# A change to a kernel

A Trainium2 kernel in Tile. Each change is traced through the code before it is run; then its result is given, and at the end why.

## The inputs

From the reference program:

~~~python
D_MODEL = 1024
BATCH = 1
SEQ = 512
DEPTH = 1
CHUNK = 64
LEFT_CHUNKS = 8
BAND = LEFT_CHUNKS + 1
EPS = 1e-5
D_FF = 2816
SSD_HEADS = 16
SSD_HEAD_DIM = 64
SSD_INNER = SSD_HEADS * SSD_HEAD_DIM
SSD_GROUPS = 2
SSD_STATE = 128
CONV_WIDTH = 4
CONV_DIM = SSD_INNER + 2 * SSD_GROUPS * SSD_STATE
ATT_HEADS = 8
ATT_HEAD_DIM = 64
ATT_INNER = ATT_HEADS * ATT_HEAD_DIM
MAX_REL = 256
MIX_WIDTH = SSD_INNER + ATT_INNER
PROJ_DIM = SSD_INNER + CONV_DIM + SSD_HEADS + 3 * ATT_INNER
kernel_name = "hybrid_ssd_chunkattn_macaron_block"
_drawn_inputs = setup_inputs
def setup_inputs(seed: int = 0) -> dict:
    key = jax.random.key(seed)
    ks = jax.random.split(key, 24)
    def nrm(k, shape, scale):
        return jax.random.normal(k, shape, jnp.float32) * scale
    def gain(k, n):
        return 1.0 + nrm(k, (DEPTH, n), 0.02)
    u = jax.random.uniform(ks[10], (DEPTH, SSD_HEADS), jnp.float32)
    dt0 = jnp.exp(u * (np.log(0.1) - np.log(0.001)) + np.log(0.001))
    dt_bias = dt0 + jnp.log(-jnp.expm1(-dt0))
    a_log = jnp.log(jax.random.uniform(ks[11], (DEPTH, SSD_HEADS), jnp.float32, 1.0, 16.0))
    return {
        "x": nrm(ks[0], (BATCH, SEQ, D_MODEL), 1.0),
        "ffn1_norm": gain(ks[1], D_MODEL),
        "ffn1_w_gate": nrm(ks[2], (DEPTH, D_MODEL, D_FF), D_MODEL ** -0.5),
        "ffn1_w_up": nrm(ks[3], (DEPTH, D_MODEL, D_FF), D_MODEL ** -0.5),
        "ffn1_w_down": nrm(ks[4], (DEPTH, D_FF, D_MODEL), D_FF ** -0.5),
        "mix_norm": gain(ks[5], D_MODEL),
        "w_in": nrm(ks[6], (DEPTH, D_MODEL, PROJ_DIM), D_MODEL ** -0.5),
        "conv_w": nrm(ks[7], (DEPTH, CONV_WIDTH, CONV_DIM), CONV_WIDTH ** -0.5),
        "conv_b": nrm(ks[8], (DEPTH, CONV_DIM), 0.02),
        "dt_bias": dt_bias,
        "a_log": a_log,
        "d_skip": 1.0 + nrm(ks[12], (DEPTH, SSD_HEADS), 0.1),
        "ssd_norm": gain(ks[13], SSD_INNER),
        "rel_bias": nrm(ks[14], (DEPTH, ATT_HEADS, 2 * MAX_REL + 1), 0.1),
        "w_out": nrm(ks[15], (DEPTH, MIX_WIDTH, D_MODEL), MIX_WIDTH ** -0.5),
        "ffn2_norm": gain(ks[16], D_MODEL),
        "ffn2_w_gate": nrm(ks[17], (DEPTH, D_MODEL, D_FF), D_MODEL ** -0.5),
        "ffn2_w_up": nrm(ks[18], (DEPTH, D_MODEL, D_FF), D_MODEL ** -0.5),
        "ffn2_w_down": nrm(ks[19], (DEPTH, D_FF, D_MODEL), D_FF ** -0.5),
        "final_norm": 1.0 + nrm(ks[20], (D_MODEL,), 0.02),
    }
def setup_inputs(seed=0):
    import zlib
    import numpy as np
    out = dict(_drawn_inputs(seed))
    spreads = {}
    factors = {'ffn1_norm': 5.128,
     'mix_norm': 2.827,
     'conv_b': 13.781,
     'ssd_norm': 25.174,
     'rel_bias': 24.893,
     'ffn2_norm': 22.628,
     'final_norm': 25.744,
     'd_skip': 36.316}
    for name, (base, spread) in spreads.items():
        noise = np.random.default_rng([zlib.crc32(name.encode()), seed]).standard_normal(out[name].shape)
        drawn = base * np.exp(spread * noise) if base else spread * noise
        out[name] = __import__('jax').numpy.asarray(drawn.astype(out[name].dtype))
    for name, factor in factors.items():
        out[name] = (out[name] * factor).astype(out[name].dtype)
    return out
~~~

## The kernel

This version passes the check below. Parts that the changes do not touch are left out, as marked.

~~~python
from contextlib import ExitStack
import concourse.bass as bass
import concourse.tile as tile
from concourse import mybir
from concourse._compat import with_exitstack
from concourse.masks import make_identity
F32 = mybir.dt.float32
F32R = mybir.dt.float32r
I32 = mybir.dt.int32
AF = mybir.ActivationFunctionType
ALU = mybir.AluOpType
P = 128
SEQ = 512
D = 1024
KD = D // P
DFF = 2816
NF = DFF // P
EPS = 1e-5
# ... lines 19 to 21 left out
NC = SEQ // P
# ... lines 23 to 26 left out
C_F1, C_MIX, C_F2, C_FIN, C_SSD = 0, 8, 16, 24, 32
C_CW, C_CB, C_DS, C_DTB, C_AL = 40, 88, 100, 108, 124
NPAR = 140
@with_exitstack
def hybrid_block(ctx: ExitStack, tc, xT, par, wgu1, wd1, win, wdt, wv, wo, rbt, wgu2, wd2, out):
    nc = tc.nc
    V, S, G, T = nc.vector, nc.scalar, nc.gpsimd, nc.tensor
    pool = ctx.enter_context(tc.tile_pool(name="sb", bufs=1))
    psp = ctx.enter_context(tc.tile_pool(name="ps", bufs=1, space=bass.MemoryType.PSUM))
    uid = [0]
    def sb(tag, shape, dt=F32, bufs=1):
        uid[0] += 1
        return pool.tile(shape, dt, tag=tag, name=f"{tag}_{uid[0]}", bufs=bufs)
    def mmps():
        uid[0] += 1
        return psp.tile([P, SEQ], F32, tag="mm", name=f"mm_{uid[0]}", bufs=3)
    def aux():
        uid[0] += 1
        return psp.tile([P, SEQ], F32, tag="aux", name=f"aux_{uid[0]}", bufs=5)
    def f(ap):
        return ap.bitcast(F32)
    pt = sb("par", [P, NPAR])
    x = sb("x", [P, KD, SEQ])
    S.dma_start(out=pt, in_=par)
    ones = sb("ones", [P, P])
    G.memset(ones, 1.0)
    ident = sb("ident", [P, P])
    make_identity(nc, ident)
    warm = aux()
    for n in range(10):
        T.matmul(warm[:, 0:P], lhsT=ones, rhs=ones, start=True, stop=True)
    onesr = sb("onesr", [P, P], F32R)
    S.copy(out=onesr, in_=ones)
    dtw = sb("dtw", [P, KD, 16])
    tri = sb("tri", [P, P])
    cst = sb("s48", [P, 3, P], F32R)
# ... lines 63 to 69 stand in the diff
    onf = sb("fs", [P, 2, P], bufs=2)
    G.memset(onf, 0.0)
# ... lines 72 to 77 stand in the diff
        lo = sb("wlo", list(src.shape), F32R, bufs=4)
        V.tensor_tensor(out=lo, in0=src, in1=f(hi), op=ALU.subtract)
# ... lines 80 to 107 stand in the diff
    def add_squares(acc, src, first):
        if first:
            S.activation(out=acc, in_=src, func=AF.Square)
        else:
            sq = sb("fh", [P, SEQ], bufs=2)
            S.activation(out=sq, in_=src, func=AF.Square)
            V.tensor_tensor(out=acc, in0=acc, in1=sq, op=ALU.add)
    def rsqrt_tiny(v, n):
        t = sb("rq_t", [P, n], I32)
        V.tensor_scalar(out=t, in0=v.bitcast(I32), scalar1=1, scalar2=None, op0=ALU.logical_shift_right)
        y = sb("rq_y", [P, n], I32)
        V.tensor_scalar(out=y, in0=t, scalar1=-1.0, scalar2=float(0x5F3759DF), op0=ALU.mult, op1=ALU.add)
        yf = y.bitcast(F32)
        for i in range(3):
# ... lines 122 to 126 left out
            V.scalar_tensor_tensor(out=y2, in0=r, scalar=1.5, in1=yf, op0=ALU.add, op1=ALU.mult)
            yf = y2
        return yf
    def rstd_rows(ps, m, n):
        v = sb("rq_v", [P, m])
        V.tensor_scalar(out=v, in0=ps[:, 0:m], scalar1=1.0 / n, scalar2=EPS, op0=ALU.mult, op1=ALU.add)
        return rsqrt_tiny(v, m)
    def rstd_begin(acc, n):
        ps = aux()
        for t in range(NC):
            T.matmul(ps[:, t:t + 1], lhsT=acc[:, t * P:(t + 1) * P], rhs=ones[:, 0:1], start=True, stop=True)
        r = rstd_rows(ps, NC, n)
        return diag_parts(r, NC, sb("s51", [P, NC, P], F32R), sb("acc", [P, NC, P], F32R)), r
    def diag_parts(r, n, dh, dl):
        W3 = [P, n, P]
        rh = sb("rq_h", [P, n], F32R)
        V.tensor_copy(out=rh, in_=r)
        rl = sb("rq_t", [P, n])
        V.tensor_tensor(out=rl, in0=r, in1=f(rh), op=ALU.subtract)
        for d, c in ((dh, f(rh)), (dl, rl)):
            V.tensor_tensor(out=d, in0=ident.unsqueeze(1).broadcast_to(W3), in1=c.unsqueeze(2).broadcast_to(W3),
                            op=ALU.mult)
        return dh, dl
    def spread(ps, dg):
        for n, d in enumerate(dg):
            T.matmul(ps, lhsT=onesr, rhs=d.rearrange("p a b -> p (a b)"), start=(n == 0), stop=(n == 1))
    def rstd_end(dg):
        pb = aux()
        spread(pb, dg)
# ... lines 156 to 216 stand in the diff
        i -= (i - 22) % 2 if i < 30 else (i - 36) % 4
        if i not in wide or wide[i][0] != dt:
            wide[i] = dt, sb(f"s{i}", [P, n, SEQ], dt)
        return wide[i][1]
    def slot(i, shape=None, dt=F32R):
        if 22 <= i < 30 or 36 <= i < 44:
            t = wide_tile(i, dt)[:, (i - 22) % 2 if i < 30 else (i - 36) % 4]
            if shape:
                t = t[:, 0:shape[1] * shape[2]].rearrange("p (a b) -> p a b", a=shape[1])
            return t
        return sb(f"s{i}", shape or [P, SEQ], dt)
# ... lines 228 to 237 stand in the diff
            for j in range(2):
# ... lines 239 to 250 stand in the diff
    G.memset(f(dw0), 0.0)
    def norm1():
        acc = sb("acc", [P, SEQ])
        for k in range(KD):
            add_squares(acc, x[:, k], k == 0)
        dg, _ = rstd_begin(acc, D)
        S.copy(out=dw[:, :, 0:16], in_=dtw)
        S.copy(out=dw0[:, :, 0:16], in_=dtw)
        V.tensor_tensor(out=dw[:, :, 16:32], in0=dtw, in1=f(dw[:, :, 0:16]), op=ALU.subtract)
        return dg
    x2, accs = [], []
    def after1(o):
        if o == 0:
            x2.extend(xw_tiles())
            accs.append(sb("acc", [P, SEQ]))
# ... lines 266 to 272 stand in the diff
    for g in range(2):
        order += [BT + g, CT + g] + [XT + 4 * g + i for i in range(4)]
    for t in FILL1 + FILL2:
        order += ['v'] if t == 'v' else [ZT + int(t[1])] if t[0] == 'z' else [QT + int(t[1]), KT + int(t[1])]
    for t in order:
        if t == 'v':
            for i in range(4):
                ws.add(wv[:, 2 * i:2 * i + 2, :], 2, SEQ)
        else:
            ws.add(win[t], KD, P)
    for o in range(KD):
        ws.add(wo[o, :, 0:8, :], 8, P)
    for o in range(0, KD, 2):
        ws.add(wo[o:o + 2, :, 8:12, :].rearrange("o p k c -> p o k c"), 2, 4 * P)
    def proj_gen(ah, al, done):
        ps = mmps()
        for k in range(KD):
            if k % 4 == 0:
                wh, wl = ws.get()
            mm3(ps, wh[:, k % 4], wl[:, k % 4], ah[k], al[k], k == 0, k == KD - 1)
            if k % 2 == 1 and k < KD - 1:
                yield
# ... lines 295 to 301 stand in the diff
            return pt[:, C_CW + 12 * j + ci:C_CW + 12 * j + ci + 1]
        S.activation(out=y, in_=u, func=AF.Identity, scale=cw(3), bias=pt[:, C_CB + ci:C_CB + ci + 1])
        for j in (2, 1, 0):
            d = 3 - j
            V.scalar_tensor_tensor(out=y[:, d:SEQ], in0=u[:, 0:SEQ - d], scalar=cw(j), in1=y[:, d:SEQ],
                                   op0=ALU.mult, op1=ALU.add)
        S.activation(out=dst, in_=y, func=AF.Silu)
    bf, cf, btk, cbm = [], [], [], []
    def bc(g):
        tiles = [slot(8 + 4 * g + i, None, F32) for i in range(2)]
        gens = [proj_gen(xh, xl, lambda ps, i=i: conv(8 + 2 * i + g, tiles[i], ps)) for i in range(2)]
        for i in (0, 0, 0, 1, 1, 1, 0, 1):
            next(gens[i], None)
            yield
        bf.append(tiles[0])
        cf.append(tiles[1])
    def bc_products(g):
        pa = aux()
        for c in range(NC - 1):
            T.transpose(out=pa[:, c * P:(c + 1) * P], in_=bf[g][:, c * P:(c + 1) * P], identity=ident)
        th = slot(10 + 4 * g, [P, NC - 1, P], F32)
        S.copy(out=th.rearrange("p c n -> p (c n)"), in_=pa[:, 0:384])
        btk.append(th)
        pa = aux()
        for c in range(NC):
            cs = slice(c * P, (c + 1) * P)
            T.matmul(pa[:, cs], lhsT=bf[g][:, cs], rhs=cf[g][:, cs], start=True, stop=True)
        t = slot(11 + 4 * g, [P, NC, P], F32)
        V.tensor_tensor(out=t, in0=pa.rearrange("p (c l) -> p c l", c=NC),
                        in1=tri.unsqueeze(1).broadcast_to([P, NC, P]), op=ALU.mult)
# ... lines 332 to 338 stand in the diff
        V.tensor_tensor(out=Y[i], in0=Y[i], in1=z, op=ALU.mult)
        add_squares(acc3, Y[i], i == 0)
    prev = [None, None]
    def ssd_decay(st):
        g, c = st["g"], st["c"]
        st["r"] = []
        for q in range(2):
            h0 = 8 * g + 4 * q
            for src, tag in ((dah, "fu"), (dal, "fh")):
                r = sb(tag, [P, 4, P], F32R, bufs=2)
                G.tensor_tensor(out=r, in0=f(src[:, c, h0:h0 + 4]).unsqueeze(2).broadcast_to([P, 4, P]),
                                in1=tri.unsqueeze(1).broadcast_to([P, 4, P]), op=ALU.mult)
                st["r"].append(r)
    def ssd_in(st):
        g, c = st["g"], st["c"]
        cs = slice(c * P, (c + 1) * P)
        heads = slice(8 * g, 8 * g + 8)
        pa = aux()
        for j in range(4):
            T.transpose(out=pa[:, j * P:(j + 1) * P], in_=Y[4 * g + j][:, cs], identity=ident)
        xd = slot(36 + c % 2, None, F32)
        V.tensor_tensor(out=xd.rearrange("p (h d) -> p h d", h=8), in0=pa.rearrange("p (h d) -> p h d", h=8),
                        in1=dt[:, c, heads].unsqueeze(2).broadcast_to([P, 8, HD]), op=ALU.mult)
        st["xd"] = xd
        for j in range(4):
            i = 4 * g + j
            S.activation(out=Y[i][:, cs], in_=Y[i][:, cs], func=AF.Copy, scale=pt[:, C_DS + i:C_DS + i + 1])
    def ssd_mask(st):
        g, c = st["g"], st["c"]
        heads = slice(8 * g, 8 * g + 8)
        st["m"] = []
        for q in range(2):
            h0 = 8 * g + 4 * q
            pg = aux()
# ... lines 373 to 400 left out
    def ssd_out(st):
        g, c, xd = st["g"], st["c"], st["xd"]
        cs = slice(c * P, (c + 1) * P)
        if c > 0:
# ... lines 405 to 409 left out
            V.tensor_tensor(out=yo, in0=pyo, in1=st["ee"], op=ALU.mult)
        py = aux()
        for h in range(8):
            T.matmul(py[HD * (h % 2):HD * (h % 2) + HD, (h // 2) * P:(h // 2 + 1) * P],
                     lhsT=xd[:, h * HD:(h + 1) * HD], rhs=st["m"][h // 4][:, (h % 4) * P:(h % 4 + 1) * P],
                     start=True, stop=True)
        for j in range(4):
            i = 4 * g + j
            V.tensor_tensor(out=Y[i][:, cs], in0=Y[i][:, cs], in1=py[:, j * P:(j + 1) * P], op=ALU.add)
            if c > 0:
                V.tensor_tensor(out=Y[i][:, cs], in0=Y[i][:, cs], in1=yo[:, j * P:(j + 1) * P], op=ALU.add)
    def ssd_state(st):
        g, c = st["g"], st["c"]
        heads = slice(8 * g, 8 * g + 8)
        if c == NC - 1:
            return
        pst = aux()
        T.matmul(pst, lhsT=btk[g][:, c], rhs=st["dd"], start=True, stop=True)
        nw = slot(16 + 2 * g + c % 2, None, F32)
        if c == 0:
            S.copy(out=nw, in_=pst)
        else:
            V.tensor_tensor(out=nw.rearrange("p (h d) -> p h d", h=8), in0=prev[g].rearrange("p (h d) -> p h d", h=8),
                            in1=cd[:, c, heads].unsqueeze(2).broadcast_to([P, 8, HD]), op=ALU.mult)
            V.tensor_tensor(out=nw, in0=nw, in1=pst, op=ALU.add)
        prev[g] = nw
    vs = []
    def do_v():
        vps = [mmps(), mmps(), mmps(), aux()]
        for k in range(KD):
            wh, wl = ws.get()
            for t in range(4):
                ts_ = slice(t * P, (t + 1) * P)
                mm3(vps[t], xh[k][:, ts_], xl[k][:, ts_], wh[:, 0], wl[:, 0], k == 0, k == KD - 1)
# ... lines 444 to 450 stand in the diff
            S.copy(out=vt[:, :, 0::3], in_=a4)
            V.tensor_tensor(out=vt[:, :, 1:3], in0=a4, in1=f(vt[:, :, 0::3]), op=ALU.subtract)
            vs.append(vt)
# ... lines 454 to 460 stand in the diff
        if n == 0:
            t = [slot(sl[0]), slot(sl[1])]
            for e, r, o in ((0, lo, up), (1, up, lo)):
                S.copy(out=t[e][r], in_=a[r])
                V.tensor_tensor(out=t[e][o], in0=a[r], in1=f(t[e][r]), op=ALU.subtract)
            qk[j] += t
        else:
            t = [slot(i) for i in sl[2:]]
            hi = sb("fs", [P, SEQ], F32R, bufs=2)
            S.copy(out=hi, in_=a)
            V.tensor_tensor(out=t[2], in0=a, in1=f(hi), op=ALU.subtract)
            for e, r, o in ((0, lo, up), (1, up, lo)):
                S.copy(out=t[e][r], in_=hi[r])
                S.copy(out=t[e][o], in_=hi[r])
            qk[j] += t
    def qk_gen(j):
        for n in range(2):
            yield from proj_gen(xh, xl, lambda ps: do_qk(j, n, ps))
    def fill_by(names):
        for t in names:
            if t == 'v':
                yield from do_v()
            elif t[0] == 'z':
                yield from proj_gen(xh, xl, lambda ps: gate(int(t[1]), ps))
            else:
                yield from qk_gen(int(t[1]))
    def fill1():
        yield from bc(1)
        for i in range(4, 8):
            yield from proj_gen(xh, xl, lambda ps: conv(i, Y[i], ps))
        yield from fill_by(FILL1)
    class Filler:
        def __init__(self, gen, total, slots):
            self.gen, self.rate, self.due = gen, total / slots, 0.0
# ... lines 495 to 499 left out
    ps = mmps()
# ... lines 501 to 504 left out
    for _ in range(3):
        next(bc0)
    dg, r = rstd_begin(accs[0], D)
    rcol = sb("rcol", [P, NC])
    V.tensor_copy(out=rcol, in_=r)
    for _ in range(3):
        next(bc0)
    rs = rstd_end(dg)
    acc3 = sb("acc", [P, SEQ])
    dtr = slot(44, None, F32)
    V.tensor_tensor(out=dtr[0:32], in0=ps[0:32], in1=rs[0:32], op=ALU.mult)
    pa = aux()
    for c in range(NC):
        T.transpose(out=pa[:, c * 32:(c + 1) * 32], in_=dtr[0:32, c * P:(c + 1) * P], identity=ident[0:32, 0:32])
# ... lines 519 to 521 left out
    v0 = dtt[:, 0]
    V.tensor_tensor(out=v0, in0=pa4[:, :, 0:16], in1=pt[:, C_DTB:C_DTB + 16].unsqueeze(1).broadcast_to(W4), op=ALU.add)
    vv = dtt[:, 1]
    V.tensor_tensor(out=vv, in0=v0, in1=pa4[:, :, 16:32], op=ALU.add)
    ab = dtt[:, 2]
    V.scalar_tensor_tensor(out=ab, in0=vv, scalar=-1.0, in1=vv, op0=ALU.mult, op1=ALU.max)
    e = dtt[:, 3]
    S.activation(out=e, in_=ab, func=AF.Exp, scale=-1.0)
    d2 = dtt[:, 4]
    V.tensor_scalar(out=d2, in0=e, scalar1=2.0, scalar2=None, op0=ALU.add)
    r2 = dtt[:, 5]
    V.reciprocal(out=r2, in_=d2)
    zr = dtt[:, 6]
    V.tensor_tensor(out=zr, in0=e, in1=r2, op=ALU.mult)
    z2 = dtt[:, 7]
    V.tensor_tensor(out=z2, in0=zr, in1=zr, op=ALU.mult)
    hs = sb("dt8", W4)
    V.tensor_scalar(out=hs, in0=z2, scalar1=2.0 / 17.0, scalar2=None, op0=ALU.mult)
    for n in (15, 13, 11, 9, 7, 5, 3):
        V.scalar_tensor_tensor(out=hs, in0=hs, scalar=2.0 / n, in1=z2, op0=ALU.add, op1=ALU.mult)
    lp = dtt[:, 2]
    V.scalar_tensor_tensor(out=lp, in0=hs, scalar=2.0, in1=zr, op0=ALU.add, op1=ALU.mult)
    dt = sb("dt9", W4)
    V.scalar_tensor_tensor(out=dt, in0=vv, scalar=0.0, in1=lp, op0=ALU.max, op1=ALU.add)
    ea = sb("dt10", [P, NH])
    S.activation(out=ea, in_=pt[:, C_AL:C_AL + 16], func=AF.Exp)
    dtA = dtt[:, 3]
    V.scalar_tensor_tensor(out=dtA, in0=dt, scalar=-1.0, in1=ea.unsqueeze(1).broadcast_to(W4), op0=ALU.mult, op1=ALU.mult)
    dah = sb("dt11", W4, F32R)
    V.tensor_copy(out=dah, in_=dtA)
    dal = sb("dt12", W4, F32R)
    V.tensor_tensor(out=dal, in0=dtA, in1=f(dah), op=ALU.subtract)
    cd = sb("dt13", W4)
    dout = sb("dt14", W4)
    for _ in bc0:
        pass
    for i in range(4):
        for _ in proj_gen(xh, xl, lambda ps: conv(i, Y[i], ps)):
# ... lines 560 to 563 left out
    S.activation(out=cd.rearrange("p c h -> p (c h)"), in_=pa[:, 0:64], func=AF.Exp)
# ... lines 565 to 573 left out
    for n in range(8):
        nxt = steps[n + 1] if n < 7 else None
# ... lines 576 to 588 left out
    for _ in fill.gen:
# ... lines 590 to 592 left out
        traw = sb("fu", [P, SEQ], bufs=2)
        S.dma_start(out=traw, in_=rbt[hd])
        tb = sb("fh", [P, SEQ], bufs=2)
        G.tensor_scalar(out=tb, in0=traw, scalar1=-1.0, scalar2=None, op0=ALU.mult)
# ... lines 597 to 610 left out
        V.tensor_tensor_reduce(out=sc[:, 0:w], in0=psx[:, 0:w], in1=st["tb"][:, SEQ - w:SEQ], scale=1.0,
                               scalar=3.0e38, op0=ALU.add, op1=ALU.min, accum_out=mn)
        pr = slot(20 + i % 2, None, F32) if i > 1 else sb("fs", [P, SEQ], bufs=2)
        sm = sb("sm", [P, 1], bufs=4)
        S.activation(out=pr[:, 0:w], in_=sc[:, 0:w], func=AF.Exp, scale=-1.0, bias=mn, accum_out=sm)
        ri = sb("ri", [P, 1], bufs=4)
        V.reciprocal(out=ri, in_=sm)
        V.tensor_scalar(out=pr[:, 0:w], in0=pr[:, 0:w], scalar1=ri, scalar2=None, op0=ALU.mult)
        st["pr"] = pr
    def att_transpose(st):
# ... lines 621 to 625 left out
        for n, (t, src) in enumerate(((wide_tile(36), None), (wide_tile(40), wide_tile(36)))):
            d = t[:, 0:i + 1, i * P:(i + 1) * P]
            p3 = pp[:, 0:w].rearrange("p (a b) -> p a b", b=P)
            if n == 0:
                S.copy(out=d, in_=p3)
            else:
                V.tensor_tensor(out=d, in0=p3, in1=f(src[:, 0:i + 1, i * P:(i + 1) * P]), op=ALU.subtract)
    def att_values(hd):
        pth, ptl = wide_tile(36), wide_tile(40)
        j, e = hd // 2, hd % 2
        rows, other = slice(HD * e, HD * e + HD), slice(HD - HD * e, P - HD * e)
        if e == 0:
            a = (44, 46, 0, 2)[j]
            ath.append(slot(a))
            atl.append(slot(a + 1))
        po = aux()
        todo = [(0, pth)] + [(kt, p) for kt in range(1, NC) for p in (pth, ptl)] + [(0, ptl)]
        for n, (kt, p) in enumerate(todo):
            v2 = vs[kt][:, j, 2 * e:2 * e + 2].rearrange("p c d -> p (c d)")
            T.matmul(po[:, kt * P:SEQ], lhsT=v2, rhs=p[:, kt, kt * P:SEQ], start=(n == 0), stop=(n == len(todo) - 1))
        t = sb("fu", [P, SEQ], bufs=2)
        S.copy(out=t[rows], in_=po[other])
        V.tensor_tensor(out=t[rows], in0=po[rows], in1=t[rows], op=ALU.add)
        S.copy(out=ath[j][rows], in_=t[rows])
        V.tensor_tensor(out=atl[j][rows], in0=t[rows], in1=f(ath[j][rows]), op=ALU.subtract)
    def fill2():
        dg, _ = rstd_begin(acc3, D)
        gh, gl = [], []
        total = 8 * len(FILL2)
        for n, _ in enumerate(fill_by(FILL2)):
            if n == total - 1 - KD // 2 - NPRE:
                rs3 = rstd_end(dg)
            for i in range(max(0, 2 * (n - total + KD // 2)), 2 * (n - total + KD // 2 + 1)):
                hi, lo = xw_slot(i)()
                split_act(Y[i], pt[:, C_SSD + i:C_SSD + i + 1], hi, lo)
                gh.append(hi)
# ... lines 662 to 668 stand in the diff
            yield from proj_gen(gh, gl, lambda ps: done(o, ps))
    steps = [dict(hd=hd, i=i) for hd in range(AH) for i in (3, 2, 1, 0)]
    fill = Filler(fill2(), RATE2, 2 * len(steps))
    LAG, VLAG = 2, 1
    for n in range(len(steps) + LAG + VLAG):
        if n < len(steps):
            st = steps[n]
            st["tb"] = bias_tile(st["hd"]) if st["i"] == 3 else steps[n - 1]["tb"]
            att_scores(st)
        m = n - LAG - VLAG
        if m >= 0 and steps[m]["i"] == 0:
            att_values(steps[m]["hd"])
        m = n - LAG
        if 0 <= m < len(steps):
            att_transpose(steps[m])
            fill()
# ... lines 685 to 695 stand in the diff
        ps = mmps()
        for k in range(4):
# ... lines 698 to 707 stand in the diff
        add_squares(accs[2], x[:, o], o == 0)
        S.activation(out=x[:, o], in_=x[:, o], func=AF.Copy, scale=pt[:, C_FIN + o:C_FIN + o + 1])
# ... lines 710 to 751 stand in the diff
            V.reciprocal(out=y, in_=sd)
            q = sb("rq_t", [P, 2])
            V.tensor_tensor(out=q, in0=y, in1=y, op=ALU.mult)
            r = sb("rq_r", [P, 2])
# ... lines 756 to 762 stand in the diff
            T.matmul(pb[:, 0:H], lhsT=ones, rhs=dg.rearrange("p a b -> p (a b)"), start=True, stop=True)
            for k0, k1 in ((0, 3), (3, 6), (6, 8)):
# ... lines 765 to 772 stand in the diff
    a = {}
    def tiles(w):
        K, M = w.shape
        return np.ascontiguousarray(w.reshape(K // P, P, M // P, P).transpose(2, 1, 0, 3))
    def cols(v):
        return v.reshape(-1, P).T
    a["xT"] = np.ascontiguousarray(g["x"][0].T.reshape(KD, P, SEQ).transpose(1, 0, 2))
    rep = lambda v: np.broadcast_to(v[None, :], (P, v.shape[0]))
# ... lines 781 to 784 left out
    for n in (1, 2):
        a[f"wgu{n}"] = np.ascontiguousarray(
            np.stack([tiles(g[f"ffn{n}_w_gate"][0]), tiles(g[f"ffn{n}_w_up"][0])], axis=1))
        a[f"wd{n}"] = tiles(g[f"ffn{n}_w_down"][0])
    w = g["w_in"][0]
    a["win"] = tiles(np.concatenate([w[:, 0:2560], w[:, 2576:3600]], axis=1))
    a["wdt"] = np.ascontiguousarray(w[:, 2560:2576].reshape(KD, P, 16).transpose(1, 0, 2))
    a["wv"] = np.ascontiguousarray(w[:, 3600:4112].reshape(KD, P, SEQ).transpose(1, 0, 2))
    a["wo"] = tiles(g["w_out"][0])
    rel = np.clip(np.arange(P)[:, None] + 384 - np.arange(SEQ)[None, :], -256, 256) + 256
    a["rbt"] = np.ascontiguousarray(g["rel_bias"][0][:, rel])
    return a
_ORDER = ["xT", "par", "wgu1", "wd1", "win", "wdt", "wv", "wo", "rbt", "wgu2", "wd2"]
def kernel(**inputs):
    import numpy as _np
    import concourse.bacc as _bacc
    import concourse.tile as _tile
# ... lines 802 to 808 stand in the diff
    with _tile.TileContext(nc) as tc:
        hybrid_block(tc, *args)
    r = _run(nc, [arrays], core_ids=[0])
    got = _np.asarray(r.results[0]["outT"])
    return _np.ascontiguousarray(got.transpose(2, 1, 0).reshape(1, SEQ, D))
~~~

## The check

Each version is built for the chip and then run in the instruction-level simulator with its race detector on. The run must end, and the outputs must be finite and agree with the reference within bounds. A version can fail by a data race, a semaphore race, a deadlock, NaN or inf, wrong values, a read of memory that it has not written, or a refusal by the build. The simulator fills memory that was never written with NaN and refuses most reads of bytes that still belong to an earlier tile. Tile gives a tile its slot at its first write; tiles of one tag take their slots in the order in which the code first writes them, while other ready work may be reordered; a deadlock over slots is found when the kernel is built.

## Change 1, to the kernel above

~~~diff
--- before.py
+++ after.py
@@ -63,7 +63,7 @@
     gt, onl = cst[:, 0], cst[:, 1:3]
     G.affine_select(out=tri, in_=ones, pattern=[[1, P]], base=0, channel_multiplier=-1,
                     compare_op=ALU.is_ge, fill=0.0)
-    gtf = sb("fa", [P, P], bufs=2)
+    gtf = sb("fa", [P, P], bufs=3)
     G.affine_select(out=gtf, in_=ones, pattern=[[-1, P]], base=-1, channel_multiplier=1,
                     compare_op=ALU.is_ge, fill=0.0)
     S.copy(out=gt, in_=gtf)
@@ -72,6 +72,10 @@
     G.memset(onf[:, 0, 0:HD], 1.0)
     G.memset(onf[:, 1, HD:P], 1.0)
     S.copy(out=onl, in_=onf)
+    def load(dram, n, c):
+        raw = sb("raw", [P, n, c], bufs=4)
+        nc.sync.dma_start(out=raw, in_=dram)
+        return raw
     def wsplit(src):
         hi = sb("whi", list(src.shape), F32R, bufs=4)
         S.copy(out=hi, in_=src)
@@ -80,28 +84,28 @@
         return hi, lo
     class Stream:
         def __init__(self, look=3):
-            self.src, self.done, self.used, self.look, self.raw = [], [], 0, look, None
+            self.jobs, self.done, self.used, self.look = [], [], 0, look
         def add(self, dram, n, c):
             sub = SEQ // c
-            for a in range(0, n, sub):
-                self.src.append((dram if a == 0 else None, n, c, a, min(n, a + sub)))
-        def prepare(self):
-            dram, n, c, a, b = self.src[len(self.done)]
-            if dram is not None:
-                self.raw = sb("raw", [P, n, c], bufs=3)
-                nc.sync.dma_start(out=self.raw, in_=dram)
-            self.done.append(wsplit(self.raw[:, a:b]))
+            raw = []
+            def piece(a, b):
+                if not raw:
+                    raw.append(load(dram, n, c))
+                return wsplit(raw[0][:, a:b])
+            jobs = [lambda a=a, b=min(n, a + sub): piece(a, b) for a in range(0, n, sub)]
+            self.jobs += jobs
+            return jobs
         def get(self):
             i = self.used
             self.used += 1
-            while len(self.done) < min(len(self.src), i + 1 + self.look):
-                self.prepare()
+            while len(self.done) < min(len(self.jobs), i + 1 + self.look):
+                self.done.append(self.jobs[len(self.done)]())
             return self.done[i]
     ws = Stream()
-    def mm3(ps, sh, sl, mh, ml, start, stop):
-        T.matmul(ps, lhsT=sh, rhs=mh, start=start, stop=False)
-        T.matmul(ps, lhsT=sh, rhs=ml, start=False, stop=False)
-        T.matmul(ps, lhsT=sl, rhs=mh, start=False, stop=stop)
+    def mm3(ps, sh, sl, mh, ml, start, stop, skip=False):
+        T.matmul(ps, lhsT=sh, rhs=mh, start=start, stop=False, skip_group_check=skip)
+        T.matmul(ps, lhsT=sh, rhs=ml, start=False, stop=False, skip_group_check=skip)
+        T.matmul(ps, lhsT=sl, rhs=mh, start=False, stop=stop, skip_group_check=skip)
     def split_act(src, wcol, hi, lo):
         S.activation(out=hi, in_=src, func=AF.Copy, scale=wcol)
         V.scalar_tensor_tensor(out=lo, in0=src, scalar=wcol, in1=f(hi), op0=ALU.mult, op1=ALU.subtract)
@@ -156,61 +160,12 @@
         rs = sb("rstd", [P, SEQ], bufs=2)
         S.copy(out=rs, in_=pb)
         return rs
+    def xw_pair(k):
+        t = sb(f"xw{k}", [P, 2, SEQ], F32R)
+        return t[:, 0], t[:, 1]
     def xw_tiles():
-        return ([sb(f"xwh{k}", [P, SEQ], F32R) for k in range(KD)],
-                [sb(f"xwl{k}", [P, SEQ], F32R) for k in range(KD)])
-    def ffn_weights(wgu, wd, f0=0, o1=KD):
-        for ft in range(f0, NF):
-            ws.add(wgu[ft, 0], KD, P)
-            ws.add(wgu[ft, 1], KD, P)
-        for o in range(o1):
-            for a, b in ((0, 8), (8, 16), (16, 22)):
-                ws.add(wd[o, :, a:b, :], b - a, P)
-    def ffn(xh, xl, norm, hslots, after, first=None, last=None):
-        hh, hl = [], []
-        for ft in range(NF):
-            if ft == 0:
-                pss = first or [proj(xh, xl, mmps()), proj(xh, xl, aux())]
-                dg = None if first else norm()
-                nxt = [proj(xh, xl, mmps())]
-                dg = dg or norm()
-                if first:
-                    nxt.append(proj(xh, xl, aux()))
-                rs = rstd_end(dg)
-            elif ft == 1:
-                pss = nxt if first else nxt + [proj(xh, xl, aux())]
-            else:
-                pss = [proj(xh, xl, mmps()), proj(xh, xl, aux())]
-            a = sb("fa", [P, SEQ], bufs=2)
-            V.tensor_tensor(out=a, in0=pss[0], in1=rs, op=ALU.mult)
-            s = sb("fs", [P, SEQ], bufs=2)
-            S.activation(out=s, in_=a, func=AF.Silu)
-            u = sb("fu", [P, SEQ], bufs=2)
-            V.tensor_tensor(out=u, in0=pss[1], in1=rs, op=ALU.mult)
-            h = sb("fh", [P, SEQ], bufs=2)
-            V.tensor_tensor(out=h, in0=s, in1=u, op=ALU.mult)
-            hi, lo = hslots[ft]()
-            S.copy(out=hi, in_=h)
-            V.tensor_tensor(out=lo, in0=h, in1=f(hi), op=ALU.subtract)
-            hh.append(hi)
-            hl.append(lo)
-        for o in range(KD):
-            if o == KD - 1 and last:
-                last(hh, hl)
-                break
-            ps = mmps()
-            for a in range(0, NF, 4):
-                wh, wl = ws.get()
-                for k in range(a, min(a + 4, NF)):
-                    mm3(ps, wh[:, k - a], wl[:, k - a], hh[k], hl[k], k == 0, k == NF - 1)
-            V.scalar_tensor_tensor(out=x[:, o], in0=ps, scalar=0.5, in1=x[:, o], op0=ALU.mult, op1=ALU.add)
-            after(o)
-    def proj(xh, xl, ps):
-        for k in range(KD):
-            if k % 4 == 0:
-                wh, wl = ws.get()
-            mm3(ps, wh[:, k % 4], wl[:, k % 4], xh[k], xl[k], k == 0, k == KD - 1)
-        return ps
+        p = [xw_pair(k) for k in range(KD)]
+        return [hi for hi, _ in p], [lo for _, lo in p]
     wide = {}
     def wide_tile(i, dt=F32R):
         n = 2 if i < 30 else 4
@@ -228,10 +183,216 @@
     def pair_slot(a, b):
         return lambda: (slot(a), slot(b))
     def xw_slot(k):
-        return lambda: (sb(f"xwh{k}", [P, SEQ], F32R), sb(f"xwl{k}", [P, SEQ], F32R))
-    x1h, x1l = xw_tiles()
+        return lambda: xw_pair(k)
+    HS = SEQ // 2
+    LO, HI = slice(0, HS), slice(HS, SEQ)
+    XC = list(range(8, 18)) + list(range(22, 40))
+    HSLOT = list(range(0, 8)) + list(range(18, 22)) + list(range(44, 48))
+    BLOCKS = ((0, 8), (8, 16), (16, 22))
+    turn = [0]
+    def wsplit8(src):
+        i = turn[0] % 4
+        turn[0] += 1
+        hi = sb(f"xw{2 * i}", [P, KD, P], F32R)
+        S.copy(out=hi, in_=src)
+        lo = sb(f"xw{2 * i + 1}", [P, KD, P], F32R)
+        V.tensor_tensor(out=lo, in0=src, in1=f(hi), op=ALU.subtract)
+        return hi, lo
+    class GateUp:
+        def __init__(self, wgu, ft):
+            self.wgu, self.ft = wgu, ft
+        def G(self):
+            self.g = load(self.wgu[self.ft, 0], KD, P)
+            return wsplit8(self.g)
+        def S21(self):
+            self.u = load(self.wgu[self.ft, 1], KD, P)
+            self.s = wide_tile(40, F32) if self.ft % 2 else sb("sx", [P, 4, SEQ])
+            sv = self.s.rearrange("p a (k c) -> p a k c", c=P)
+            G.tensor_tensor(out=sv[:, 1], in0=self.u[:, 0:4], in1=self.u[:, 4:8], op=ALU.add)
+            G.tensor_tensor(out=sv[:, 0], in0=sv[:, 1], in1=self.g[:, 0:4], op=ALU.subtract)
+            G.tensor_tensor(out=sv[:, 2], in0=self.g[:, 0:4], in1=self.u[:, 0:4], op=ALU.subtract)
+            G.tensor_tensor(out=sv[:, 3], in0=self.g[:, 4:8], in1=sv[:, 0], op=ALU.subtract)
+            self.sv = self.s.rearrange("p a (k c) -> p (a k) c", c=P)
+            return wsplit8(self.sv[:, 0:8])
+        def S34(self):
+            return wsplit8(self.sv[:, 8:16])
+        def U(self):
+            return wsplit(self.u[:, 4:8])
+    def schedule(f0, f1, first):
+        out = []
+        for ft in range(f0, f1):
+            if first and ft == f0:
+                out += [("P1", ft), ("P1", ft + 1), ("P2", ft), ("P2", ft + 1), ("P6", ft), ("P5", ft)]
+            elif first and ft == f0 + 1:
+                out += [("P7", ft - 1), ("P6", ft), ("P5", ft), ("P3", ft - 1), ("P4", ft - 1)]
+            else:
+                out += [("P1", ft), ("P7", ft - 1), ("P2", ft), ("P6", ft), ("P5", ft), ("P3", ft - 1), ("P4", ft - 1)]
+        return out
+    PIECE = {"P1": ("G", 0), "P2": ("G", 4), "P6": ("S21", 0), "P5": ("S21", 4), "P7": ("S34", 0), "P3": ("S34", 4),
+             "P4": ("U", 0)}
+    def ffn_weights(wgu, wd, f0, last=0):
+        made, seen = {}, set()
+        def gate_up(sched):
+            for p, ft in sched:
+                kind = PIECE[p][0]
+                if (kind, ft) not in seen:
+                    seen.add((kind, ft))
+                    job = made.setdefault(ft, GateUp(wgu, ft))
+                    ws.jobs.append(getattr(job, kind))
+        for n, (a, b) in enumerate(BLOCKS):
+            gate_up(schedule(max(a, f0) if n == 0 else a + 1, min(b + 1, NF), n == 0))
+            if n == 2:
+                gate_up([("P7", NF - 1), ("P3", NF - 1), ("P4", NF - 1)])
+            at = len(ws.jobs)
+            for o in range(KD - last if n == 2 else KD):
+                ws.add(wd[o, :, a:b, :], b - a, P)
+            if n == 2:
+                u, j = ws.jobs[at - 1], ws.jobs[at:]
+                ws.jobs[at - 1:] = [j[0], u, j[2], j[1], j[3]] + j[4:]
+    class XCombos:
+        def __init__(self, wcol, raw):
+            self.wcol = wcol
+            it = iter(XC)
+            two = lambda: (slot(next(it)), slot(next(it)))
+            self.b1, self.t1, self.t4 = [[two() for _ in range(2)] for _ in range(3)]
+            self.b2, self.t23 = [[two() for _ in range(4)] for _ in range(2)]
+            self.xw = [slot(i, None, F32) for i in raw]
+        def half(self, t, j):
+            return [p[:, (j % 2) * HS:(j % 2 + 1) * HS] for p in t[j // 2]]
+        def split(self, dst, src):
+            S.copy(out=dst[0], in_=src)
+            V.tensor_tensor(out=dst[1], in0=src, in1=f(dst[0]), op=ALU.subtract)
+        def weigh(self, src, k):
+            V.tensor_scalar(out=self.xw[k], in0=src, scalar1=pt[:, self.wcol + k:self.wcol + k + 1], scalar2=None,
+                            op0=ALU.mult)
+        def base(self, k):
+            if k < 4:
+                self.split(self.half(self.b1, k), self.xw[k][:, LO])
+            else:
+                self.split(self.b2[k - 4], self.xw[k])
+        def sums(self, k):
+            xw = self.xw[k]
+            if k < 4:
+                G.tensor_tensor(out=xw[:, LO], in0=xw[:, HI], in1=xw[:, LO], op=ALU.subtract)
+            else:
+                t = sb("fu", [P, SEQ], bufs=2)
+                G.tensor_tensor(out=t.rearrange("p (a b) -> p a b", a=2),
+                                in0=xw[:, HI].unsqueeze(1).broadcast_to([P, 2, HS]),
+                                in1=self.xw[k - 4].rearrange("p (a b) -> p a b", a=2), op=ALU.subtract)
+                G.tensor_tensor(out=xw[:, LO], in0=xw[:, LO], in1=t[:, LO], op=ALU.subtract)
+                self.t = t
+        def parts(self, k):
+            if k < 4:
+                self.split(self.half(self.t1, k), self.xw[k][:, LO])
+            else:
+                self.split(self.t23[k - 4], self.t)
+                self.split(self.half(self.t4, k - 4), self.xw[k][:, LO])
+        def moving(self, p, k):
+            if p == "P1":
+                return self.half(self.b1, k)
+            if p == "P5":
+                return self.half(self.t1, k)
+            if p == "P4":
+                return self.half(self.t4, k)
+            t, h = {"P2": (self.b2, LO), "P3": (self.b2, HI), "P6": (self.t23, LO), "P7": (self.t23, HI)}[p]
+            return [a[:, h] for a in t[k]]
+    def ffn(xc, norm, f0, after, first=None, last=None, n_last=0):
+        st = {}
+        hh, hl = {}, {}
+        rs = []
+        def finish(ft, h):
+            i = HSLOT[2 * (ft % 8)], HSLOT[2 * (ft % 8) + 1]
+            hh[ft], hl[ft] = slot(i[0]), slot(i[1])
+            S.copy(out=hh[ft], in_=h)
+            V.tensor_tensor(out=hl[ft], in0=h, in1=f(hh[ft]), op=ALU.subtract)
+        def run(p, ft):
+            if ft not in st:
+                st[ft] = dict(X=mmps(), W=aux(), abc=sb("fa", [P, 3, HS], bufs=3))
+            d = st[ft]
+            X, W, abc = d["X"][:, LO], d["W"], d["abc"]
+            kind, a = PIECE[p]
+            if kind not in d:
+                d[kind] = ws.get()
+            wh, wl = d[kind]
+            ps = {"P2": W[:, LO], "P5": W[:, HI], "P3": W[:, HI]}.get(p, X)
+            for k in range(4):
+                mh, ml = xc.moving(p, k)
+                for n, (sw, m) in enumerate(((wh, mh), (wh, ml), (wl, mh))):
+                    T.matmul(ps, lhsT=sw[:, a + k], rhs=m, start=(p in ("P1", "P2", "P5") and k == 0 and n == 0),
+                             stop=(k == 3 and n == 2), skip_group_check=True)
+            if p in ("P1", "P6", "P7"):
+                S.copy(out=abc[:, ("P1", "P6", "P7").index(p)], in_=X)
+            if p == "P7":
+                V.tensor_tensor(out=abc[:, 0::2], in0=W.rearrange("p (a b) -> p a b", a=2), in1=abc[:, 0::2], op=ALU.add)
+            elif p == "P3":
+                V.tensor_tensor(out=abc[:, 1], in0=W[:, HI], in1=abc[:, 1], op=ALU.add)
+                g = abc[:, 0:2].rearrange("p a b -> p (a b)")
+                V.tensor_tensor(out=g, in0=g, in1=rs[0], op=ALU.mult)
+                s = d["s"] = sb("fs", [P, SEQ], bufs=2)
+                S.activation(out=s, in_=g, func=AF.Silu)
+                G.tensor_tensor(out=s, in0=s, in1=rs[0], op=ALU.mult)
+            elif p == "P4":
+                h = sb("fh", [P, SEQ], bufs=2)
+                V.tensor_tensor(out=h[:, LO], in0=X, in1=d["s"][:, LO], op=ALU.mult)
+                V.tensor_tensor(out=h[:, HI], in0=d["s"][:, HI], in1=abc[:, 2], op=ALU.mult)
+                finish(ft, h)
+                del st[ft]
+        def first_tile():
+            a = sb("fa", [P, SEQ], bufs=3)
+            V.tensor_tensor(out=a, in0=first[0], in1=rs[0], op=ALU.mult)
+            s = sb("fs", [P, SEQ], bufs=2)
+            S.activation(out=s, in_=a, func=AF.Silu)
+            u = sb("fu", [P, SEQ], bufs=2)
+            V.tensor_tensor(out=u, in0=first[1], in1=rs[0], op=ALU.mult)
+            h = sb("fh", [P, SEQ], bufs=2)
+            V.tensor_tensor(out=h, in0=s, in1=u, op=ALU.mult)
+            finish(0, h)
+        def down(o, a, b, ps):
+            for c in range(a, b, 4):
+                wh, wl = ws.get()
+                for k in range(c, min(c + 4, b)):
+                    mm3(ps, wh[:, k - c], wl[:, k - c], hh[k], hl[k], k == a, k == b - 1)
+                yield
+        def add(o, ps):
+            V.scalar_tensor_tensor(out=x[:, o], in0=ps, scalar=0.5, in1=x[:, o], op0=ALU.mult, op1=ALU.add)
+        for n, (a, b) in enumerate(BLOCKS):
+            sched = schedule(max(a, f0) if n == 0 else a + 1, min(b + 1, NF), n == 0)
+            for i, (p, ft) in enumerate(sched):
+                run(p, ft)
+                if n == 0 and i == 1:
+                    dg = norm()
+                if n == 0 and i == 4:
+                    rs.append(rstd_end(dg))
+                    if first:
+                        first_tile()
+            o0 = 0
+            if n == 2:
+                pss = [mmps(), mmps()]
+                gens = [down(o, a, b, pss[o]) for o in range(2)]
+                run("P7", NF - 1)
+                next(gens[0])
+                run("P3", NF - 1)
+                run("P4", NF - 1)
+                next(gens[1])
+                for o in range(2):
+                    for _ in gens[o]:
+                        pass
+                    add(o, pss[o])
+                    after(o)
+                o0 = 2
+            for o in range(o0, KD - n_last if n == 2 else KD):
+                ps = mmps()
+                for _ in down(o, a, b, ps):
+                    pass
+                add(o, ps)
+                if n == 2:
+                    after(o)
+            if n == 2 and last:
+                last([hh[k] for k in range(a, b)], [hl[k] for k in range(a, b)])
     first = [mmps(), aux()]
-    raws = [sb("raw", [P, KD, P], bufs=3) for _ in range(2)]
+    xc1 = XCombos(C_F1, range(8))
+    b12 = [(slot(44 + i), slot(46 + i)) for i in range(2)]
+    raws = [sb("raw", [P, KD, P], bufs=4) for _ in range(2)]
     for k in range(KD):
         nc.sync.dma_start(out=x[:, k], in_=xT[:, k])
         if k in (0, 3):
@@ -239,12 +400,25 @@
                 ks = slice(4 * (k > 0), 4 * (k > 0) + 4)
                 nc.sync.dma_start(out=raws[j][:, ks], in_=wgu1[0, j, :, ks])
     for k in range(KD):
-        split_act(x[:, k], pt[:, C_F1 + k:C_F1 + k + 1], x1h[k], x1l[k])
+        xc1.weigh(x[:, k], k)
+        xc1.base(k)
+        if k < 4:
+            xc1.split(xc1.half(b12, k), xc1.xw[k][:, HI])
         if k % 4 == 0:
             pieces = [wsplit(raws[j][:, k:k + 4]) for j in range(2)]
+        xc1.sums(k)
         for j in range(2):
             wh, wl = pieces[j]
-            mm3(first[j], wh[:, k % 4], wl[:, k % 4], x1h[k], x1l[k], k == 0, k == KD - 1)
+            if k < 4:
+                for h, t in ((LO, xc1.b1), (HI, b12)):
+                    mh, ml = xc1.half(t, k)
+                    for n, (sw, m) in enumerate(((wh, mh), (wh, ml), (wl, mh))):
+                        T.matmul(first[j][:, h], lhsT=sw[:, k], rhs=m, start=(k == 0 and n == 0 and h is LO), stop=False,
+                                 skip_group_check=True)
+            else:
+                mm3(first[j], wh[:, k % 4], wl[:, k % 4], *xc1.b2[k - 4], False, k == KD - 1, skip=True)
+    for k in range(KD):
+        xc1.parts(k)
     S.dma_start(out=dtw, in_=wdt)
     dwb = sb("s50", [P, 2, KD, 32], F32R)
     dw, dw0 = dwb[:, 0], dwb[:, 1]
@@ -266,7 +440,7 @@
         split_act(x[:, o], pt[:, C_MIX + o:C_MIX + o + 1], x2[0][o], x2[1][o])
         add_squares(accs[0], x[:, o], o == 0)
     ffn_weights(wgu1, wd1, 1)
-    ffn(x1h, x1l, norm1, [pair_slot(2 * i, 2 * i + 1) for i in range(NF)], after1, first=first)
+    ffn(xc1, norm1, 1, after1, first=first)
     xh, xl = x2
     ZT, XT, BT, CT, QT, KT = 0, 8, 16, 18, 20, 24
     order = []
@@ -295,7 +469,7 @@
         done(ps)
         yield
     def conv(ci, dst, ps):
-        u = sb("fa", [P, SEQ], bufs=2)
+        u = sb("fa", [P, SEQ], bufs=3)
         V.tensor_tensor(out=u, in0=ps, in1=rs, op=ALU.mult)
         y = sb("fs", [P, SEQ], bufs=2)
         def cw(j):
@@ -332,7 +506,7 @@
         cbm.append(t)
     Y = [slot(i, None, F32) for i in range(8)]
     def gate(i, ps):
-        a = sb("fa", [P, SEQ], bufs=2)
+        a = sb("fa", [P, SEQ], bufs=3)
         V.tensor_tensor(out=a, in0=ps, in1=rs, op=ALU.mult)
         z = sb("fs", [P, SEQ], bufs=2)
         S.activation(out=z, in_=a, func=AF.Silu)
@@ -444,7 +618,7 @@
                 if t % 2 == 1 and k < KD - 1:
                     yield
         for t in range(4):
-            a = sb("fa", [P, SEQ], bufs=2)
+            a = sb("fa", [P, SEQ], bufs=3)
             V.tensor_scalar(out=a, in0=vps[t], scalar1=rcol[:, t:t + 1], scalar2=None, op0=ALU.mult)
             vt = wide_tile(22 + 2 * t).rearrange("p a (b c d) -> p (a b) c d", b=2, c=4)
             a4 = a.rearrange("p (b c d) -> p b c d", b=4, c=2)
@@ -454,7 +628,7 @@
         yield
     qk = [[], [], [], []]
     def do_qk(j, n, ps):
-        a = sb("fa", [P, SEQ], bufs=2)
+        a = sb("fa", [P, SEQ], bufs=3)
         V.scalar_tensor_tensor(out=a, in0=ps, scalar=(-(HD ** -0.5), 1.0)[n], in1=rs, op0=ALU.mult, op1=ALU.mult)
         sl = ((32, 33, 34, 35, 50), (8, 9, 10, 11, 48), (16, 17, 30, 31, 51), (12, 13, 14, 15, 49))[j]
         lo, up = slice(0, HD), slice(HD, P)
@@ -662,7 +836,7 @@
                 gl.append(lo)
             yield
         def done(o, ps):
-            t = sb("fa", [P, SEQ], bufs=2)
+            t = sb("fa", [P, SEQ], bufs=3)
             V.tensor_tensor(out=t, in0=ps, in1=rs3, op=ALU.mult)
             V.tensor_tensor(out=x[:, o], in0=x[:, o], in1=t, op=ALU.add)
         for o in range(KD):
@@ -685,11 +859,7 @@
         fill()
     for _ in fill.gen:
         pass
-    x3h, x3l = [], []
-    for a, b in ((8, 9), (10, 11), (12, 13), (14, 15), (16, 17), (30, 31), (32, 33), (34, 35)):
-        hi, lo = pair_slot(a, b)()
-        x3h.append(hi)
-        x3l.append(lo)
+    xc3 = XCombos(C_F2, (4, 5, 6, 7, 18, 19, 20, 21))
     accs.append(sb("acc", [P, SEQ]))
     for o in range(KD):
         wh, wl = ws.get()
@@ -698,10 +868,12 @@
             a = slice(k * P, (k + 1) * P)
             mm3(ps, wh[:, 0, a], wl[:, 0, a], ath[k], atl[k], k == 0, k == 3)
         V.tensor_tensor(out=x[:, o], in0=x[:, o], in1=ps, op=ALU.add)
-        split_act(x[:, o], pt[:, C_F2 + o:C_F2 + o + 1], x3h[o], x3l[o])
+        xc3.weigh(x[:, o], o)
+        xc3.base(o)
         add_squares(accs[1], x[:, o], o == 0)
-    hs2 = [pair_slot(i, i + 1) for i in list(range(18, 30, 2)) + list(range(36, 44, 2))]
-    hs2 += [xw_slot(k) for k in range(KD)] + [pair_slot(i, i + 1) for i in range(0, 8, 2)]
+        xc3.sums(o)
+        xc3.parts(o)
+    NL = 3
     def after2(o):
         if o == 0:
             accs.append(sb("acc", [P, SEQ]))
@@ -710,42 +882,40 @@
         if o == 0:
             S.activation(out=sb("rq_o0", [P, 1]), in_=ones[:, 0:1], func=AF.Sqrt)
     def last2(hh, hl):
-        o = KD - 1
+        a, b = BLOCKS[2]
         wt = []
-        free = [(8, 9), (10, 11), (12, 13), (14, 15), (16, 17), (30, 31)]
-        for a, b in ((0, 8), (8, 16), (16, 22)):
-            raw = sb("raw", [P, b - a, P], bufs=3)
-            nc.sync.dma_start(out=raw, in_=wd2[o, :, a:b, :])
-            for c in range(0, b - a, 4):
-                src = raw[:, c:min(c + 4, b - a)]
-                si = free[len(wt)]
-                hi, lo = slot(si[0], list(src.shape)), slot(si[1], list(src.shape))
-                S.copy(out=hi, in_=src)
-                V.tensor_tensor(out=lo, in0=src, in1=f(hi), op=ALU.subtract)
-                wt.append((hi, lo))
+        for n, o in enumerate(range(KD - NL, KD)):
+            raw = load(wd2[o, :, a:b, :], b - a, P)
+            hi, lo = [t.rearrange("p a b -> p (a b)")[:, 0:(b - a) * P].rearrange("p (a b) -> p a b", b=P) for t in
+                      (wide_tile(22 + 2 * n), wide_tile(28) if n == 0 else wide_tile(36)[:, 2 * n - 2:2 * n])]
+            S.copy(out=hi, in_=raw)
+            V.tensor_tensor(out=lo, in0=raw, in1=f(hi), op=ALU.subtract)
+            wt.append((hi, lo))
         H = SEQ // 2
         sq = sb("fh", [P, SEQ], bufs=2)
-        pv = aux()
-        for t in range(NC):
-            T.matmul(pv[:, t:t + 1], lhsT=accs[2][:, t * P:(t + 1) * P], rhs=ones[:, 0:1], start=True, stop=True)
-        v0 = sb("rq_o1", [P, NC])
-        V.tensor_scalar(out=v0, in0=pv[:, 0:NC], scalar1=1.0 / D, scalar2=EPS, op0=ALU.mult, op1=ALU.add)
         for half in range(2):
             ts_ = slice(half * H, half * H + H)
-            ps = mmps()
-            for k in range(NF):
-                hi, lo = wt[k // 4]
-                mm3(ps[:, 0:H], hi[:, k % 4], lo[:, k % 4], hh[k][:, ts_], hl[k][:, ts_], k == 0, k == NF - 1)
-            V.scalar_tensor_tensor(out=x[:, o, ts_], in0=ps[:, 0:H], scalar=0.5, in1=x[:, o, ts_], op0=ALU.mult, op1=ALU.add)
-            S.activation(out=sq[:, ts_], in_=x[:, o, ts_], func=AF.Square)
+            for n, o in enumerate(range(KD - NL, KD)):
+                ps = mmps()
+                hi, lo = wt[n]
+                for k in range(b - a):
+                    mm3(ps[:, 0:H], hi[:, k], lo[:, k], hh[k][:, ts_], hl[k][:, ts_], k == 0, k == b - a - 1)
+                V.scalar_tensor_tensor(out=x[:, o, ts_], in0=ps[:, 0:H], scalar=0.5, in1=x[:, o, ts_], op0=ALU.mult,
+                                       op1=ALU.add)
+                S.activation(out=sq[:, ts_], in_=x[:, o, ts_], func=AF.Square)
+                if o < KD - 1:
+                    V.tensor_tensor(out=accs[2][:, ts_], in0=accs[2][:, ts_], in1=sq[:, ts_], op=ALU.add)
+                    S.activation(out=x[:, o, ts_], in_=x[:, o, ts_], func=AF.Copy, scale=pt[:, C_FIN + o:C_FIN + o + 1])
             pv = aux()
-            for t in range(2):
-                tt = slice(half * H + t * P, half * H + (t + 1) * P)
-                T.matmul(pv[:, t:t + 1], lhsT=sq[:, tt], rhs=ones[:, 0:1], start=True, stop=True)
+            for i, src in enumerate((accs[2], sq)):
+                for t in range(2):
+                    tt = slice(half * H + t * P, half * H + (t + 1) * P)
+                    T.matmul(pv[:, 2 * i + t:2 * i + t + 1], lhsT=src[:, tt], rhs=ones[:, 0:1], start=True, stop=True)
             S.activation(out=x[:, o, ts_], in_=x[:, o, ts_], func=AF.Copy, scale=pt[:, C_FIN + o:C_FIN + o + 1])
+            v0 = sb("rq_o1", [P, 2])
+            V.tensor_scalar(out=v0, in0=pv[:, 0:2], scalar1=1.0 / D, scalar2=EPS, op0=ALU.mult, op1=ALU.add)
             v = sb("rq_v", [P, 2])
-            V.scalar_tensor_tensor(out=v, in0=pv[:, 0:2], scalar=1.0 / D, in1=v0[:, 2 * half:2 * half + 2],
-                                   op0=ALU.mult, op1=ALU.add)
+            V.scalar_tensor_tensor(out=v, in0=pv[:, 2:4], scalar=1.0 / D, in1=v0, op0=ALU.mult, op1=ALU.add)
             sd = sb("rq_q", [P, 2])
             S.activation(out=sd, in_=v, func=AF.Sqrt)
             y = sb("rq_y", [P, 2])
@@ -756,7 +926,7 @@
             V.scalar_tensor_tensor(out=r, in0=q, scalar=-0.5, in1=v, op0=ALU.mult, op1=ALU.mult)
             rs = sb("rq_o0", [P, 2])
             V.scalar_tensor_tensor(out=rs, in0=r, scalar=1.5, in1=y, op0=ALU.add, op1=ALU.mult)
-            dg = sb("fa", [P, 2, P], bufs=2)
+            dg = sb("fa", [P, 2, P], bufs=3)
             V.tensor_tensor(out=dg, in0=ident.unsqueeze(1).broadcast_to([P, 2, P]),
                             in1=rs.unsqueeze(2).broadcast_to([P, 2, P]), op=ALU.mult)
             pb = aux()
@@ -765,8 +935,8 @@
                 V.tensor_tensor(out=x[:, k0:k1, ts_], in0=x[:, k0:k1, ts_],
                                 in1=pb[:, 0:H].unsqueeze(1).broadcast_to([P, k1 - k0, H]), op=ALU.mult)
                 (nc.sync if k0 != 3 else S).dma_start(out=out[:, k0:k1, ts_], in_=x[:, k0:k1, ts_])
-    ffn_weights(wgu2, wd2, 0, KD - 1)
-    ffn(x3h, x3l, lambda: rstd_begin(accs[1], D)[0], hs2, after2, last=last2)
+    ffn_weights(wgu2, wd2, 0, NL)
+    ffn(xc3, lambda: rstd_begin(accs[1], D)[0], 0, after2, last=last2, n_last=NL)
 def _layout(i):
     import numpy as np
     g = {k: np.asarray(v) for k, v in i.items()}
@@ -802,7 +972,7 @@
     from concourse import mybir as _mybir
     from concourse.bass_utils import run_bass_kernel_spmd as _run
     arrays = _layout(inputs)
-    nc = _bacc.Bacc("TRN2", target_bir_lowering=False, num_devices=1)
+    nc = _bacc.Bacc("TRN2", target_bir_lowering=False, num_devices=1, dynamic_dma_scratch_size=1024)
     args = [nc.dram_tensor(n, arrays[n].shape, _mybir.dt.from_np(arrays[n].dtype), kind="ExternalInput").ap()
             for n in _ORDER]
     args.append(nc.dram_tensor("outT", (P, KD, SEQ), F32, kind="ExternalOutput").ap())
~~~

### Trace

1. Hunks in order.
- `fa` goes to `bufs=3`; `load` makes `raw` with `bufs=4`.
- `Stream` holds job closures; `mm3` gains `skip`.
- `xw{k}` replaces `xwh{k}`/`xwl{k}`: eight tags of 4 KiB.
- The old `ffn` and `proj` go. `wsplit8`, `GateUp`, `schedule`, `XCombos` and a new `ffn` come, with tag `sx` (8 KiB), `XC` and `HSLOT`.
- The prologue loop builds `xc1`, `b12` and the two `first` banks, then runs a separate loop of `parts`.
- The second FFN builds `xc3` on raw slots 4 to 7 and 18 to 21. `last2` handles three output tiles of the last block.
- `dynamic_dma_scratch_size=1024`.

2. Algebra of the weights. `sv[:,1]` = u0+u1 = S1; `sv[:,0]` = S1−g0 = S2; `sv[:,2]` = g0−u0 = S3; `sv[:,3]` = g1−S2 = S4. `PIECE` gives P6 offset 0 of S21 (S2), P5 offset 4 (S1), P7 S3, P3 S4, P4 u[4:8]. This is the seven-product scheme with gate and up as block rows.

3. Algebra of the inputs. For k<4, `sums` leaves T1 = HI−LO in `xw[k][LO]`. For k≥4, `t` holds T2 = B22−T1 in its first half and T3 = B22−B12 in its second; `xw[k][LO]` becomes B21−T2 = −T4. X then runs P1, P1+P6, +P7, +(−T4 product) = C21. `abc[0]` becomes P1+P2, `abc[1]` U2+P5+P3, `abc[2]` U3+P5. The formulas are right provided that each k has its own T2 and T3.

4. Does each k have its own? `sums` ends with `self.t = t`, one attribute. `parts(k)` for k≥4 does `self.split(self.t23[k - 4], self.t)`. In the prologue, `xc1.sums(k)` sits inside `for k in range(KD):`, and the calls `xc1.parts(k)` are in a second loop after it.
- k=0: `sums` writes T1 in `xw[0][LO]`; `self.t` is unset.
- k=4: `self.t` is the T2/T3 of tile 4.
- k=5 and k=6 each replace it.
- k=7: `self.t` is the tile of 7.
- Second loop: `parts(0)` to `parts(3)` split T1 correctly. `parts(4)` splits `self.t`, the tile of k=7, into `t23[0]`; 5 and 6 do the same into `t23[1]` and `t23[2]`; only `parts(7)` is right.

5. Does anything refill `self.t` or `t23` before use? `base` writes `b1` and `b2`; `weigh` writes `xw`; no other printed line writes `t23`. `moving("P6", k)` returns `t23[k][:, LO]` and P7 the HI half. For ft=1 to 21 of the first FFN, three of four k terms of P6 and P7 pair S2 and S3 rows with the wrong tile. X carries P6 to C12, C21 and C22. The terms do not cancel, since T4 and T1 are per k and right. The values stay finite: all bytes of that `t` were written. Tile 0 comes from `first` and is unharmed. In the second FFN `xc3.sums(o)` is followed at once by `xc3.parts(o)`, so `xc3` is right.

6. Lifetime of those `t` tiles, tag `fu`, two slots. Tiles 4, 5 and 6 are last read by the second Pool op of `sums`; only tile 7 is read later. Four writes through two slots therefore proceed with no cycle and no stale read.

7. PSUM flags of the split tile. In `first[j]`, only k=0, n=0, LO has `start`. The Trainium skill's PSUM page says that `first_mm` clears the bits of the whole bank, so HI's first matmul overwrites and later ones add. In W, P2 starts LO and P5 starts HI, which clears LO's bits but not its data; nothing accumulates in LO afterwards. P3 adds to HI after P7 has read P5 alone: the schedule places P7 of ft−1 before P3 of ft−1. X is started by P1 only. These hold.

8. PSUM slots in the first block: `mm` has `first[0]`, X of ft 1 and X of ft 2, three of three. `aux` has `first[1]`, W1, W2, the statistics tile and `pb`, five of five. `first_tile` follows `rstd_end` at i=4 and frees both; P4 of ft 1 frees X1 before ft 3 needs its bank beside X2. At block 3, `pss` takes two slots beside X of 21, which fits.

9. `fa` slots: abc of ft 1, abc of ft 2 and `first_tile`'s `a` make three. Each abc frees at its P4, so a third abc always has a slot. `sx` holds even tiles; `S34` of ft is queued before `S21` of ft+2. Odd tiles reuse `wide_tile(40, F32)`, with Tile ordering the reuse.

10. Job order at the last block: the list becomes P7's S34, down 0 first piece, U, down 1 first, down 0 second, down 1 second. `run("P7")`, `next(gens[0])`, P3 (cached S34), P4 (U), `next(gens[1])`, then gens[0] and gens[1] match. Each down of block 3 has pieces 4 and 2. `HSLOT[2*(ft%8)]` reuses a slot only after its block's downs.

11. Engine rules: the Pool operations take SBUF only; PSUM readers are Scalar and Vector, with one PSUM input each. `P7`'s add has W in PSUM and abc in SBUF.

12. Space, in bytes: slots 0 to 51 106496, `x` 16384, small constants 3120, `raw` 16384, `whi`/`wlo` 16384, `fs`/`fu`/`fh` 12288, `fa` 9216, `acc` 2048, `rstd` 4096, `xw` 32768, `sx` 8192, `dt8` to `dt14` 1600. The sum is 228976 plus a few hundred, under 229376 (224 KiB). If the 1024 is taken from each partition the limit is 228352, and the sum is over by under 1 KiB. The Trainium skill gives only the 16 KiB default reserve, and some allocations are in left-out lines, so a refusal is possible but not established.

13. Weighing. The single `self.t`, overwritten by four `sums` before any `parts`, is certain on every schedule and corrupts 21 of 22 hidden tiles of the first FFN. No cycle, unordered access or unwritten read was found. A refusal for space would come first, but rests on a reserve that is not settled. The forecast is finite but wrong outputs.

Verdict before the run: it gives wrong values (chance of passing: 4 in 100).

### Result

The version was refused by the build.

~~~text
ValueError: Not enough space for pool "sb" with 224.28125 kb per partition, max_allocated=0 in MemoryType.SB. There was 222.8740234375 kb per partition left
  Pool allocated at kernel.py:34
  line 980, in kernel: hybrid_block(tc, *args)
~~~

## Trying a fix

The message says that pool "sb" needs 224.28125 kb per partition (229664 bytes) and has 222.8740234375 kb (228223 bytes), an excess of 1441 bytes. Step 12 named this possibility; its 228976 bytes lack 688 of small tiles and padding. The change adds `sx` (8192 bytes), a fourth `raw` and wider, third `fa` buffers, so the old small tags no longer fit. A repair must free at least 1441 bytes; this one is to do so without dropping buffers. `dt8` to `dt14` take 1600 bytes and live only in the mixer, while `sx` serves only the FFNs and `dtw` ends in `norm1`. Sharing those two tags keeps the new depths. Separately, step 4 holds: one `self.t` serves four tiles, so `xc1.parts(k)` belongs inside the loop, as for `xc3`.

~~~diff
--- before.py
+++ after.py
@@ -418,5 +418,4 @@
             else:
                 mm3(first[j], wh[:, k % 4], wl[:, k % 4], *xc1.b2[k - 4], False, k == KD - 1, skip=True)
-    for k in range(KD):
         xc1.parts(k)
     S.dma_start(out=dtw, in_=wdt)
@@ -710,5 +709,6 @@
     z2 = dtt[:, 7]
     V.tensor_tensor(out=z2, in0=zr, in1=zr, op=ALU.mult)
-    hs = sb("dt8", W4)
+    dts = sb("sx", [P, 5, NC, NH])
+    hs = dts[:, 0]
     V.tensor_scalar(out=hs, in0=z2, scalar1=2.0 / 17.0, scalar2=None, op0=ALU.mult)
     for n in (15, 13, 11, 9, 7, 5, 3):
@@ -716,16 +716,17 @@
     lp = dtt[:, 2]
     V.scalar_tensor_tensor(out=lp, in0=hs, scalar=2.0, in1=zr, op0=ALU.add, op1=ALU.mult)
-    dt = sb("dt9", W4)
+    dt = dts[:, 1]
     V.scalar_tensor_tensor(out=dt, in0=vv, scalar=0.0, in1=lp, op0=ALU.max, op1=ALU.add)
-    ea = sb("dt10", [P, NH])
+    ea = dts[:, 2, 0]
     S.activation(out=ea, in_=pt[:, C_AL:C_AL + 16], func=AF.Exp)
     dtA = dtt[:, 3]
     V.scalar_tensor_tensor(out=dtA, in0=dt, scalar=-1.0, in1=ea.unsqueeze(1).broadcast_to(W4), op0=ALU.mult, op1=ALU.mult)
-    dah = sb("dt11", W4, F32R)
+    dahl = sb("dtw", [P, 2, NC, NH], F32R)
+    dah = dahl[:, 0]
     V.tensor_copy(out=dah, in_=dtA)
-    dal = sb("dt12", W4, F32R)
+    dal = dahl[:, 1]
     V.tensor_tensor(out=dal, in0=dtA, in1=f(dah), op=ALU.subtract)
-    cd = sb("dt13", W4)
-    dout = sb("dt14", W4)
+    cd = dts[:, 3]
+    dout = dts[:, 4]
     for _ in bc0:
         pass
~~~

The seven tags give back 1600 bytes: 229664 becomes 228064, under 228223 by 159. The shared tags pass from the first FFN to the mixer and, for `sx`, to the second FFN, with no overlapping lives in code order. Each `self.t` is now split before the next `sums` replaces it. The remaining risks are a slot cycle that the refusal hid, left-out uses of the `dt` views, and the accuracy of the seven-product sums. Chance of passing: 80 in 100.

The patched version passed the check.

The run confirms that the pool fits and that no other fault stops the check. No run had the old loop of `xc1.parts(k)` in a program that built, so that hunk is not proven alone; the patched version was not run on a chip. The patch cures the refusal and keeps every buffer. Its cost is that the mixer's tiles and the FFN tiles in `sx` now wait for each other, and so do the tiles in `dtw`. The shape behind `W4` stands on a left-out line.

## Why change 1 failed

A pool must hold, per partition, the padded bytes of every tag times its buffers, and the build compares that sum with what the DMA scratch leaves.

By the printed lines the change grows the pool by 17408 bytes: 4096 in `raw`, 5120 in `fa`, 8192 in `sx`. The eight `xw` tags only replace sixteen of half the size. Against the 16 KiB default reserve on the Trainium skill's SBUF page, the smaller scratch likely frees 15360, so 2048 had to come from slack. Before the change, the larger reserve was matched by the smaller pool.

On a chip. The build refuses this version, so no program exists and nothing reaches a chip.

The trace in hindsight. Step 12 reached the right place and left it open: "a refusal is possible but not established". Its large items do add to 228976, but the rest was waved off as "a few hundred, under 229376". Only 400 bytes remained there, and the pool exceeds even the full 224 KiB by 288, so no reading of the scratch made it fit.

Most of the omitted small tiles, such as `rcol`, `sm`, `ri` and most of the `rq_*`, are printed, `sm` and `ri` with `bufs=4`, and Tile pads SBUF tiles to 32 bytes per partition. The step's own limit with the scratch counted, 228352, was already passed by 624 before any of them. "Over by under 1 KiB" is also wrong: the excess is 1441 bytes.

Step 13 says that a refusal "rests on a reserve that is not settled", which is false for the same reason, and it ranked wrong values first. Step 4's fault, one `self.t` overwritten before `parts`, stands in the printed code, but the refusal kept it from being run. The patched version does not have it.

To carry over. When a change adds tags or buffers, even if it also shrinks the DMA scratch, add every tag's padded bytes times its buffers, small ones included, and compare the sum with 224 KiB less the scratch. That limit is an upper bound: here the build had 129 bytes less than 228352 left. A total within a few hundred bytes of the limit must be finished before any later fault is ranked first.
